# A change to a kernel

A Trainium2 kernel in Tile. Each change is traced through the code before it is run; then its result is given, and at the end why.

## The inputs

From the reference program:

~~~python
D_MODEL = 2048
BATCH = 1
SEQ = 256
DEPTH = 1
PLE_DIM = 256
ATTN_HEADS = 8
ATTN_HEAD_DIM = 128
ATTN_BLOCK = 128
MLSTM_HEADS = 4
MLSTM_QK_DIM = 128
MLSTM_V_DIM = 256
MLSTM_CHUNK = 64
CONV_WIDTH = 4
ATTN_WIDTH = ATTN_HEADS * ATTN_HEAD_DIM
MLSTM_QK_WIDTH = MLSTM_HEADS * MLSTM_QK_DIM
MLSTM_WIDTH = MLSTM_HEADS * MLSTM_V_DIM
MIX_WIDTH = ATTN_WIDTH + MLSTM_WIDTH
D_FF = -(-8 * D_MODEL // (3 * 256)) * 256
IN_WIDTHS = (ATTN_WIDTH, ATTN_WIDTH, ATTN_WIDTH, ATTN_HEADS,
             MLSTM_QK_WIDTH, MLSTM_QK_WIDTH, MLSTM_WIDTH, MLSTM_HEADS, MLSTM_HEADS, MLSTM_WIDTH)
IN_COLS = sum(IN_WIDTHS)
EPS = 1e-6
kernel_name = 'fox_mlstm_parallel_hybrid_block'
_first_inputs = setup_inputs
_narrow_inputs = setup_inputs
~~~

The reference program's inputs, by name, type and shape:

~~~text
x: float32 [1, 256, 2048]
p: float32 [1, 1, 256, 256]
w_norm_mix: float32 [1, 2048]
w_in: float32 [1, 2048, 6160]
fox_f_bias: float32 [1, 8]
q_norm_w: float32 [1, 128]
k_norm_w: float32 [1, 128]
mlstm_conv_w: float32 [1, 4, 1024]
mlstm_conv_b: float32 [1, 1024]
mlstm_i_bias: float32 [1, 4]
mlstm_f_bias: float32 [1, 4]
mlstm_out_norm_w: float32 [1, 1024]
w_out: float32 [1, 2048, 2048]
w_norm_ffn: float32 [1, 2048]
w_ffn_gate: float32 [1, 2048, 5632]
w_ffn_up: float32 [1, 2048, 5632]
w_ffn_down: float32 [1, 5632, 2048]
w_norm_ple: float32 [1, 2048]
w_ple_gate: float32 [1, 2048, 2048]
w_ple_proj: float32 [1, 256, 2048]
w_ple_post_norm: float32 [1, 2048]
~~~

## The kernel

This version passes the check below.

~~~python
from contextlib import ExitStack, contextmanager
import concourse.bass as bass
import concourse.tile as tile
from concourse import mybir
from concourse.masks import make_identity
F32 = mybir.dt.float32
F32R = mybir.dt.float32r
BF16 = mybir.dt.bfloat16
I32 = mybir.dt.int32
AF = mybir.ActivationFunctionType
ALU = mybir.AluOpType
AX = mybir.AxisListType
P = 128
EPS = 1e-6
NEG = -1e30
def block_kernel(ctx, tc, x, p, w_norm_mix, w_in, fox_f_bias, q_norm_w, k_norm_w, conv_w, conv_b,
                 i_bias, f_bias, out_norm_w, w_out, w_norm_ffn, w_gate, w_up, w_down, w_norm_ple,
                 w_ple_gate, w_ple_proj, w_ple_post, out):
    nc = tc.nc
    x, p, out = x[0], p[0, 0], out[0]
    w_in, w_out, w_gate, w_up, w_down = w_in[0], w_out[0], w_gate[0], w_up[0], w_down[0]
    w_ple_gate, w_ple_proj = w_ple_gate[0], w_ple_proj[0]
    D = x.shape[1]
    DFF = w_gate.shape[1]
    KD = D // P
    const = ctx.enter_context(tc.tile_pool(name="const", bufs=1))
    res = ctx.enter_context(tc.tile_pool(name="res", bufs=1))
    act = ctx.enter_context(tc.tile_pool(name="act", bufs=8))
    wpool = ctx.enter_context(tc.tile_pool(name="wpool", bufs=4))
    small = ctx.enter_context(tc.tile_pool(name="small", bufs=2))
    ps = ctx.enter_context(tc.tile_pool(name="ps", bufs=2, space=bass.MemoryType.PSUM))
    ident = const.tile([P, P], F32, name="ident")
    make_identity(nc, ident)
    rows_a = const.tile([16, P], F32, name="rows_a")
    nc.sync.dma_start(out=rows_a, in_=w_norm_mix[0].rearrange("(a c) -> a c", c=P))
    warm = const.tile([P, 1], F32, name="warm")
    nc.vector.memset(warm, 0.0)
    nc.scalar.activation(warm, warm, AF.Copy)
    xres = res.tile([P, 2, D], F32, name="xres")
    x_v = x.rearrange("(b p) k -> p b k", p=P)
    def load_x(c0, c1):
        nc.sync.dma_start(out=xres[:, :, c0:c1], in_=x_v[:, :, c0:c1])
    rows_b = const.tile([82, P], F32, name="rows_b")
    def load_rows_b():
        r0 = 0
        for src in (w_norm_ffn[0], w_norm_ple[0], out_norm_w[0], conv_w[0].rearrange("t c -> (t c)"), conv_b[0],
                    q_norm_w[0], k_norm_w[0]):
            nr = src.shape[0] // P
            nc.gpsimd.dma_start(out=rows_b[r0:r0 + nr, :], in_=src.rearrange("(a c) -> a c", c=P))
            r0 += nr
    gb = const.tile([P, 16], F32, name="gb")
    nc.gpsimd.dma_start(out=gb[:, 0:8], in_=fox_f_bias[0].partition_broadcast(P))
    nc.gpsimd.dma_start(out=gb[:, 8:12], in_=f_bias[0].partition_broadcast(P))
    nc.gpsimd.dma_start(out=gb[:, 12:16], in_=i_bias[0].partition_broadcast(P))
    vec_a = const.tile([P, 16], F32, name="vec_a")
    vec_b = const.tile([P, 82], F32, name="vec_b")
    def load_vec(rows, vec, n):
        t = ps.tile([P, 512], F32, name="tr")
        nc.tensor.transpose(t[:, 0:n], rows, ident[0:n, 0:n])
        nc.vector.tensor_copy(vec, t[:, 0:n])
    v_ffn, v_ple, v_on, v_cw, v_cb = 0, 16, 32, 40, 72
    v_q, v_k = 80, 81
    @contextmanager
    def in_order(engines):
        traced = nc.cur_bb.bb.instructions
        start = len(traced)
        yield
        last = {}
        for ins in list(traced[start:]):
            if ins.engine in engines:
                if ins.engine in last:
                    tc.add_manual_dep(ins, last[ins.engine].name,
                                      mybir.DependencyInfo(mybir.DependencyClass.NoSync, mybir.DependencyReason.DATA),
                                      reason="in_order")
                last[ins.engine] = ins
    def rsqrt(y, ss, scale, shape):
        v = small.tile(shape, F32, name="rs_v")
        t = small.tile(shape, F32, name="rs_t")
        nc.vector.tensor_scalar(v, ss, scale, EPS, ALU.mult, ALU.add)
        nc.vector.tensor_scalar(t.bitcast(I32), v.bitcast(I32), 1, None, ALU.logical_shift_right)
        nc.vector.tensor_scalar(y.bitcast(I32), t.bitcast(I32), -1, 0x5f3759df, ALU.mult, ALU.add)
        for _ in range(3):
            nc.vector.tensor_tensor(t, y, y, op=ALU.mult)
            nc.vector.scalar_tensor_tensor(t, v, -0.5, t, op0=ALU.mult, op1=ALU.mult)
            nc.vector.scalar_tensor_tensor(y, t, 1.5, y, op0=ALU.add, op1=ALU.mult)
    def sumsq(dst, src):
        sq = small.tile([P, 512], BF16, name="sq")
        n = src.shape[-1]
        nc.scalar.activation(sq[:, 0:n], src, AF.Square, accum_out=dst)
    def new_act():
        return (act.tile([P, 4, 256], F32R, name="act_h"), act.tile([P, 4, 256], F32R, name="act_l"))
    def split(dst, k, nk, src, scale=None):
        hi, lo = dst[0][:, k:k + nk, :], dst[1][:, k:k + nk, :]
        if scale is None:
            nc.scalar.copy(hi, src)
            nc.vector.tensor_tensor(lo, src, hi.bitcast(F32), op=ALU.subtract)
        else:
            nc.scalar.activation(hi, src, AF.Copy, scale=scale)
            nc.vector.scalar_tensor_tensor(lo, src, scale, hi.bitcast(F32), op0=ALU.mult, op1=ALU.subtract)
    bg = []
    class Task:
        def __init__(self, steps, after=()):
            self.steps, self.after, self.done = steps, after, False
            bg.append(self)
    def advance(width):
        for t in list(bg):
            if width and all(a.done for a in t.after):
                width -= 1
                if next(t.steps, bg) is bg:
                    t.done = True
                    bg.remove(t)
    def finish():
        while bg:
            advance(2)
    def transpose_in(dst, srcs, k0, scales):
        n = len(scales)
        for j0 in range(0, n, 2):
            if j0:
                yield
            t = ps.tile([P, 2, 256], F32, name="tr")
            for j in range(2):
                for b in range(2):
                    nc.tensor.transpose(t[:, j, b * P:(b + 1) * P], srcs(b, j0 + j), ident)
            if scales[j0] is None:
                split(dst, k0 + j0, 2, t)
            else:
                for j in range(2):
                    split(dst, k0 + j0 + j, 1, t[:, j:j + 1, :], scales[j0 + j])
    def transpose_by_blocks(dst, tmp, srcs, scales):
        for b in range(2):
            src = srcs(b).rearrange("p (k c) -> p k c", c=P)
            for i in range(4):
                yield
                for j in range(4):
                    nc.vector.transpose(tmp[32 * j:32 * j + 32, :, b * P + 32 * i:b * P + 32 * i + 32],
                                        src[32 * i:32 * i + 32, :, 32 * j:32 * j + 32])
        for k in range(0, 4, 2):
            yield
            if scales[k] is None:
                split(dst, k, 2, tmp[:, k:k + 2, :])
            else:
                for j in (k, k + 1):
                    split(dst, j, 1, tmp[:, j:j + 1, :], scales[j])
    def linear(w, acts, c0, n, pieces=None, before=None, load=None, width=2):
        po = [ps.tile([P, 512], F32, name=f"acc{b}") for b in range(2)]
        total = w.shape[0] // P
        if pieces is None:
            step = 1024 // n if n < 512 else 2
            pieces = [(k, min(step, total - k)) for k in range(0, total, step)]
        count = 0
        for kt, nk in pieces:
            if before is None:
                advance(width)
            def piece(name, dt):
                return wpool.tile([P, 1024], dt, name=name)[:, 0:nk * n].rearrange("p (k n) -> p k n", k=nk)
            if load is not None:
                load(kt)
            wr = piece("wr", F32)
            nc.sync.dma_start(out=wr, in_=w[kt * P:(kt + nk) * P, c0:c0 + n].rearrange("(k p) n -> p k n", p=P))
            wh, wl = piece("wh", F32R), piece("wl", F32R)
            nc.scalar.copy(wh, wr)
            nc.vector.tensor_tensor(wl, wr, wh.bitcast(F32), op=ALU.subtract)
            if before is not None:
                before(kt, nk)
            for j in range(nk):
                ah, al = acts[(kt + j) // 4]
                kk = (kt + j) % 4
                count += 1
                for b in range(2):
                    s = slice(b * P, (b + 1) * P)
                    nc.tensor.matmul(po[b][:, 0:n], ah[:, kk, s], wh[:, j, :], start=count == 1, stop=False)
                    nc.tensor.matmul(po[b][:, 0:n], ah[:, kk, s], wl[:, j, :], start=False, stop=False)
                    nc.tensor.matmul(po[b][:, 0:n], al[:, kk, s], wh[:, j, :], start=False, stop=count == total)
        return [t[:, 0:n] for t in po]
    with tc.tile_pool(name="mixp", bufs=1) as mp:
        acts_x = [new_act() for _ in range(4)]
        qs_w = const.tile([P, 1], F32, name="qs_w")
        ss_x = const.tile([P, 2, 4], F32, name="ss_x")
        rstd1 = const.tile([P, 2], F32, name="rstd1")
        x_cols = {0: 0, 1: 256, **{k: 256 + k * 128 for k in range(2, KD - 2, 2)}}
        def x_cols_at(kt):
            if kt in x_cols:
                load_x(x_cols[kt], x_cols[kt] + 256)
        x_pairs = iter(range(0, KD, 2))
        def x_pair():
            k = next(x_pairs, None)
            if k is not None:
                for _ in transpose_in(acts_x[k // 4], lambda b, j: xres[:, b, (k + j) * P:(k + j + 1) * P], k % 4,
                                      [vec_a[:, k + j:k + j + 1] for j in range(2)]):
                    pass
        def x_piece(kt, nk):
            if kt != 1:
                x_pair()
        def x_stats():
            for c in range(4):
                for b in range(2):
                    sumsq(ss_x[:, b, c:c + 1], xres[:, b, c * 512:(c + 1) * 512])
            ssr = small.tile([P, 2], F32, name="ssr")
            nc.vector.tensor_reduce(ssr, ss_x, axis=AX.X, op=ALU.add)
            rsqrt(rstd1, ssr, 1.0 / D, [P, 2])
        tasks = {}
        def params():
            load_rows_b()
            yield
            yield
            load_vec(rows_b, vec_b, 82)
            nc.vector.tensor_scalar(qs_w, vec_b[:, v_q:v_q + 1], float(P) ** -0.5, None, ALU.mult)
        def qk_norm(s, dT, vec):
            ss = small.tile([P, 2, 4], F32, name="ss_qk")
            rr = small.tile([P, 2, 4], F32, name="r_qk")
            for b in range(2):
                for h in range(4):
                    sumsq(ss[:, b, h:h + 1], s[:, b, h * P:(h + 1) * P])
                yield
            rsqrt(rr, ss, 1.0 / P, [P, 2, 4])
            for b in range(2):
                yield
                sv = s[:, b, :].rearrange("p (h d) -> p h d", d=P)
                nc.vector.tensor_tensor(sv, sv, rr[:, b, :].unsqueeze(2).broadcast_to([P, 4, P]), op=ALU.mult)
            for j0 in range(0, 4, 2):
                yield
                t = ps.tile([P, 2, 256], F32, name="tr")
                for j in range(2):
                    for b in range(2):
                        nc.tensor.transpose(t[:, j, b * P:(b + 1) * P], s[:, b, (j0 + j) * P:(j0 + j + 1) * P], ident)
                nc.scalar.activation(dT[:, j0:j0 + 2, :], t, AF.Copy, scale=vec)
        def qk_proj(c0, which, before=None):
            first = [(0, 1), (1, 1)] + [(k, 2) for k in range(2, KD, 2)]
            if before is None:
                po = linear(w_in, acts_x, c0, 512)
            else:
                with in_order((mybir.EngineType.Activation, mybir.EngineType.DVE)):
                    load_vec(rows_a, vec_a, 16)
                    po = linear(w_in, acts_x, c0, 512, before=before, load=x_cols_at, pieces=first)
                    x_stats()
                tasks["params"] = Task(params())
            s = mp.tile([P, 2, 512], F32, name="qs", bufs=2)
            for b in range(2):
                nc.scalar.activation(s[:, b, :], po[b], AF.Copy, scale=rstd1[:, b:b + 1])
            dT = mp.tile([P, 4, 256], F32, name="qkT", bufs=4)
            return dT, Task(qk_norm(s, dT, qs_w if which == "q" else vec_b[:, v_k:v_k + 1]), [tasks["params"]])
        q0 = qk_proj(0, "q", x_piece)
        k0 = qk_proj(1024, "k")
        sA = mp.tile([P, 2, 1032], F32, name="m8", bufs=3)
        sB = mp.tile([P, 2, 1032], F32, name="sB")
        for c in range(3):
            po = linear(w_in, acts_x, 3072 + c * 344, 344)
            for b in range(2):
                nc.scalar.activation(sA[:, b, c * 344:(c + 1) * 344], po[b], AF.Copy, scale=rstd1[:, b:b + 1])
        u = mp.tile([P, 8, 259], F32, name="m8", bufs=3)
        cv = mp.tile([P, 8, 256], F32, name="m8", bufs=3)
        nc.gpsimd.memset(u[:, :, 0:3], 0.0)
        def conv(j0):
            t = ps.tile([P, 2, 256], F32, name="tr")
            for j in range(2):
                for b in range(2):
                    a0 = 8 + (j0 + j) * P
                    nc.tensor.transpose(t[:, j, b * P:(b + 1) * P], sA[:, b, a0:a0 + P], ident)
            nc.scalar.copy(u[:, j0:j0 + 2, 3:259], t)
            for ch in (j0, j0 + 1):
                for tap in range(4):
                    yield
                    if tap == 0:
                        nc.vector.tensor_scalar(cv[:, ch, :], u[:, ch, 0:256], vec_b[:, v_cw + ch:v_cw + ch + 1],
                                                vec_b[:, v_cb + ch:v_cb + ch + 1], ALU.mult, ALU.add)
                    else:
                        k = v_cw + tap * 8 + ch
                        nc.vector.scalar_tensor_tensor(cv[:, ch, :], u[:, ch, tap:tap + 256], vec_b[:, k:k + 1],
                                                       cv[:, ch, :], op0=ALU.mult, op1=ALU.add)
            nc.scalar.activation(u[:, j0:j0 + 2, 0:256], cv[:, j0:j0 + 2, :], AF.Sigmoid)
            yield
            nc.vector.scalar_tensor_tensor(cv[:, j0:j0 + 2, :], u[:, j0:j0 + 2, 0:256],
                                           float(P) ** -0.5 if j0 < 4 else 1.0, cv[:, j0:j0 + 2, :],
                                           op0=ALU.mult, op1=ALU.mult)
        convs = [Task(conv(j0), [tasks["params"]]) for j0 in range(0, 8, 2)]
        for c in range(3):
            po = linear(w_in, acts_x, 4104 + c * 344, 344)
            for b in range(2):
                nc.scalar.activation(sB[:, b, c * 344:(c + 1) * 344], po[b], AF.Copy, scale=rstd1[:, b:b + 1])
        ones = mp.tile([P, P], F32, name="ones")
        Ut = mp.tile([P, P], F32, name="Ut")
        Uc = mp.tile([P, P], F32, name="Uc")
        Un = mp.tile([P, P], F32, name="Un")
        Ch = mp.tile([P, P], F32, name="Ch")
        sel = mp.tile([44, 12, P], F32R, name="sel")
        identb = mp.tile([P, P], BF16, name="identb")
        maskb = mp.tile([P, P], BF16, name="maskb")
        nc.gpsimd.memset(ones, 1.0)
        nc.gpsimd.affine_select(out=Ut, in_=ones, compare_op=ALU.is_ge, fill=0.0, base=0, pattern=[[1, P]],
                                channel_multiplier=-1)
        nc.gpsimd.memset(Ch, -1.0)
        nc.gpsimd.affine_select(out=Ch, in_=Ch, compare_op=ALU.is_ge, fill=0.0, base=63, pattern=[[0, P]],
                                channel_multiplier=-1)
        nc.gpsimd.tensor_tensor(out=Uc, in0=Ut, in1=Ch, op=ALU.add)
        nc.gpsimd.tensor_tensor(out=Un, in0=Ut, in1=ones, op=ALU.subtract)
        nc.gpsimd.memset(maskb, 0.0)
        nc.gpsimd.affine_select(out=maskb, in_=maskb, compare_op=ALU.is_ge, fill=NEG, base=0, pattern=[[-1, P]],
                                channel_multiplier=1)
        make_identity(nc, identb)
        sel0 = mp.tile([44, 12], F32, name="sel0")
        nc.gpsimd.memset(sel0, 0.0)
        for base in (0, -32):
            nc.gpsimd.affine_select(out=sel0, in_=sel0, compare_op=ALU.not_equal, fill=1.0, base=base,
                                    pattern=[[-1, 12]], channel_multiplier=1)
        nc.gpsimd.tensor_copy(sel, sel0.unsqueeze(2).broadcast_to([44, 12, P]))
        z, iz, za, zs, zt, nl = (mp.tile([P, 2, 12], F32, name=n) for n in ("z", "iz", "za", "zs", "zt", "nl"))
        R = mp.tile([44, 384], F32R, name="R")
        ncT = mp.tile([P, 2, 4], F32, name="ncT")
        nBT = mp.tile([P, 2, 4], F32, name="nBT")
        nc.gpsimd.memset(iz, 0.0)
        nc.gpsimd.memset(R.bitcast(F32), 0.0)
        def gates():
            for b in range(2):
                nc.vector.tensor_tensor(z[:, b, 0:8], sA[:, b, 0:8], gb[:, 0:8], op=ALU.add)
                nc.vector.tensor_tensor(z[:, b, 8:12], sB[:, b, 1028:1032], gb[:, 8:12], op=ALU.add)
                nc.vector.tensor_tensor(iz[:, b, 8:12], sB[:, b, 1024:1028], gb[:, 12:16], op=ALU.add)
            nc.vector.scalar_tensor_tensor(za, z, -1.0, z, op0=ALU.mult, op1=ALU.max)
            nc.scalar.activation(za, za, AF.Exp, scale=-1.0)
            yield
            nc.vector.tensor_scalar(zt, za, 2.0, None, ALU.add)
            nc.vector.reciprocal(zt, zt)
            nc.vector.tensor_tensor(zs, za, zt, op=ALU.mult)
            nc.vector.tensor_tensor(za, zs, zs, op=ALU.mult)
            nc.vector.tensor_scalar(zt, za, 1.0 / 15, None, ALU.mult)
            yield
            for d in (13, 11, 9, 7, 5, 3):
                nc.vector.scalar_tensor_tensor(zt, zt, 1.0 / d, za, op0=ALU.add, op1=ALU.mult)
            nc.vector.scalar_tensor_tensor(zs, zt, 1.0, zs, op0=ALU.add, op1=ALU.mult)
            nc.vector.tensor_scalar(zt, z, -1.0, 0.0, ALU.mult, ALU.max)
            nc.vector.scalar_tensor_tensor(nl, zs, 2.0, zt, op0=ALU.mult, op1=ALU.add)
            yield
            pr = ps.tile([P, 512], F32, name="tr")
            for c0, terms in ((0, ((nl, 0, Uc), (iz, 0, ident))),
                              (128, ((nl, 0, Un), (nl, 1, Ch), (iz, 0, ident))),
                              (256, ((nl, 1, Uc), (iz, 1, ident)))):
                for i, (a, b, m) in enumerate(terms):
                    nc.tensor.matmul(pr[0:12, c0:c0 + P], a[:, b, :], m, start=i == 0, stop=i == len(terms) - 1)
            nc.scalar.copy(R[0:12, :], pr[0:12, 0:384])
            nc.vector.tensor_tensor(R[32:44, :], pr[0:12, 0:384], R[0:12, :].bitcast(F32), op=ALU.subtract)
            yield
            pt = ps.tile([P, 512], F32, name="tr")
            for b in range(2):
                nc.tensor.matmul(pt[:, b * 4:b * 4 + 4], Uc, nl[:, b, 8:12], start=True, stop=True)
            nc.tensor.matmul(pt[:, 8:12], Ut, nl[:, 0, 8:12], start=True, stop=True)
            nc.tensor.matmul(pt[:, 12:16], ones, nl[:, 0, 8:12], start=True, stop=False)
            nc.tensor.matmul(pt[:, 12:16], Ut, nl[:, 1, 8:12], start=False, stop=True)
            nc.vector.tensor_copy(ncT, pt[:, 0:8].rearrange("p (b h) -> p b h", b=2))
            nc.vector.tensor_copy(nBT, pt[:, 8:16].rearrange("p (b h) -> p b h", b=2))
        gates_done = Task(gates())
        NK = (P, 2 * P)
        def bias_mms(t, b, h, start):
            r0 = 0 if b == 0 else 128
            nc.tensor.matmul(t[:, b, 0:NK[b]], sel[:, h, :], R[:, r0:r0 + NK[b]], start=start, stop=False)
            nc.tensor.matmul(t[:, b, b * P:(b + 1) * P], identb, maskb, start=False, stop=True)
        def transpose_probs(src):
            t = ps.tile([P, 512], F32, name="tr")
            nc.tensor.transpose(t[:, 0:128], src[:, 0, 0:P], ident)
            nc.tensor.transpose(t[:, 128:256], src[:, 1, 0:P], ident)
            nc.tensor.transpose(t[:, 256:384], src[:, 1, P:2 * P], ident)
            d = mp.tile([P, 384], F32, name="probT", bufs=2)
            nc.scalar.copy(d, t[:, 0:384])
            return d
        ssh = mp.tile([P, 2, 4], F32, name="ssh")
        rh = mp.tile([P, 2, 4], F32, name="rh")
        def mlstm(h):
            pD = ps.tile([P, 2, 256], F32, name="sc")
            for b in range(2):
                bias_mms(pD, b, 8 + h, True)
            pS = ps.tile([P, 2, 256], F32, name="sc")
            for b in range(2):
                nc.tensor.matmul(pS[:, b, 0:NK[b]], cv[:, h, b * P:(b + 1) * P], cv[:, 4 + h, 0:NK[b]], start=True, stop=True)
            mx = small.tile([P, 2], F32, name="mx")
            eb = small.tile([P, 2], F32, name="eb")
            em = small.tile([P, 2], F32, name="em")
            den = small.tile([P, 2], F32, name="den")
            for b in range(2):
                nc.vector.tensor_reduce(mx[:, b:b + 1], pD[:, b, 0:NK[b]], axis=AX.X, op=ALU.max)
            nc.vector.tensor_tensor(mx, mx, ncT[:, :, h], op=ALU.subtract)
            nc.vector.scalar_tensor_tensor(mx, nBT[:, :, h], -1.0, mx, op0=ALU.mult, op1=ALU.max)
            nc.vector.scalar_tensor_tensor(eb, ncT[:, :, h], -1.0, mx, op0=ALU.mult, op1=ALU.subtract)
            nc.scalar.activation(em, mx, AF.Exp, scale=-1.0)
            W = mp.tile([P, 2, 256], F32, name="prob", bufs=2)
            for b in range(2):
                nc.scalar.activation(W[:, b, 0:NK[b]], pD[:, b, 0:NK[b]], AF.Exp, bias=eb[:, b:b + 1])
                nc.vector.scalar_tensor_tensor(W[:, b, 0:NK[b]], pS[:, b, 0:NK[b]], 1.0, W[:, b, 0:NK[b]],
                                               op0=ALU.mult, op1=ALU.mult, accum_out=den[:, b:b + 1])
            nc.vector.scalar_tensor_tensor(den, den, -1.0, den, op0=ALU.mult, op1=ALU.max)
            nc.vector.tensor_tensor(den, den, em, op=ALU.max)
            nc.vector.reciprocal(den, den)
            yield
            WT = transpose_probs(W)
            yield
            ph = ps.tile([P, 2, 256], F32, name="tr")
            vs = slice(h * 256, (h + 1) * 256)
            nc.tensor.matmul(ph[:, 0, :], WT[:, 0:128], sB[:, 0, vs], start=True, stop=True)
            nc.tensor.matmul(ph[:, 1, :], WT[:, 128:256], sB[:, 0, vs], start=True, stop=False)
            nc.tensor.matmul(ph[:, 1, :], WT[:, 256:384], sB[:, 1, vs], start=False, stop=True)
            for b in range(2):
                nc.scalar.activation(hm[:, b, vs], ph[:, b, :], AF.Copy, scale=den[:, b:b + 1])
                sumsq(ssh[:, b, h:h + 1], hm[:, b, vs])
        hm = mp.tile([P, 2, 1024], F32, name="m8", bufs=3)
        def hm_norm():
            rsqrt(rh, ssh, 1.0 / 256, [P, 2, 4])
            yield
        heads = [Task(mlstm(h), [gates_done] + convs) for h in range(4)]
        hm_done = Task(hm_norm(), heads)
        acts_m = [None] * 4
        def attn(h, qT, kT, v):
            t = ps.tile([P, 2, 256], F32, name="sc")
            for b in range(2):
                nc.tensor.matmul(t[:, b, 0:NK[b]], qT[:, h % 4, b * P:(b + 1) * P], kT[:, h % 4, 0:NK[b]], start=True,
                                 stop=False)
                bias_mms(t, b, h, False)
            nm = small.tile([P, 2], F32, name="nm")
            rsum = small.tile([P, 2], F32, name="rsum")
            pb = mp.tile([P, 2, 256], F32, name="prob", bufs=2)
            for b in range(2):
                nc.vector.tensor_reduce(nm[:, b:b + 1], t[:, b, 0:NK[b]], axis=AX.X, op=ALU.max, negate=True)
                nc.scalar.activation(pb[:, b, 0:NK[b]], t[:, b, 0:NK[b]], AF.Exp, bias=nm[:, b:b + 1],
                                     accum_out=rsum[:, b:b + 1])
            nc.vector.reciprocal(rsum, rsum)
            for b in range(2):
                nc.vector.tensor_scalar(pb[:, b, 0:NK[b]], pb[:, b, 0:NK[b]], rsum[:, b:b + 1], None, ALU.mult)
            yield
            pT = transpose_probs(pb)
            yield
            o = ps.tile([P, 1, 256], F32, name="tr")
            vs = slice((h % 4) * P, (h % 4 + 1) * P)
            nc.tensor.matmul(o[:, 0, :], v[:, 0, vs], pT[:, 0:256], start=True, stop=False)
            nc.tensor.matmul(o[:, 0, 128:256], v[:, 1, vs], pT[:, 256:384], start=False, stop=True)
            split(acts_m[h // 4], h % 4, 1, o)
        for half in range(2):
            (qT, q_done), (kT, k_done) = (qk_proj(512, "q"), qk_proj(1536, "k")) if half else (q0, k0)
            po = linear(w_in, acts_x, 2048 + half * 512, 512)
            v = mp.tile([P, 2, 512], F32, name="v", bufs=2)
            for b in range(2):
                nc.scalar.activation(v[:, b, :], po[b], AF.Copy, scale=rstd1[:, b:b + 1])
            acts_m[half] = new_act()
            for h in range(4):
                Task(attn(half * 4 + h, qT, kT, v), [q_done, k_done, gates_done])
        sg = mp.tile([P, 2, 1024], F32, name="m8", bufs=3)
        def gated(c, po):
            for b in range(2):
                nc.scalar.activation(sg[:, b, c * 512:(c + 1) * 512], po[b], AF.Sigmoid, scale=rstd1[:, b:b + 1])
            for b in range(2):
                for h in (2 * c, 2 * c + 1):
                    vs = slice(h * 256, (h + 1) * 256)
                    nc.vector.scalar_tensor_tensor(sg[:, b, vs], hm[:, b, vs], rh[:, b, h:h + 1], sg[:, b, vs],
                                                   op0=ALU.mult, op1=ALU.mult)
            yield
            yield from transpose_in(acts_m[2 + c], lambda b, j: sg[:, b, c * 512 + j * P:c * 512 + (j + 1) * P], 0,
                                    [vec_b[:, v_on + c * 4 + j:v_on + c * 4 + j + 1] for j in range(4)])
        for c in range(2):
            po = linear(w_in, acts_x, 5136 + c * 512, 512)
            acts_m[2 + c] = new_act()
            if c:
                finish()
            Task(gated(c, po), [hm_done])
        def residual(w, acts, voff, name, pieces=None, tmp_pool=None):
            ss = const.tile([P, 2, 4], F32, name="ss_" + name)
            rstd = const.tile([P, 2], F32, name="rstd_" + name)
            def after(c, dst):
                scales = [vec_b[:, voff + c * 4 + j:voff + c * 4 + j + 1] for j in range(4)]
                if tmp_pool is None:
                    yield
                    yield from transpose_in(dst, lambda b, j: xres[:, b, c * 512 + j * P:c * 512 + (j + 1) * P], 0, scales)
                else:
                    tmp = tmp_pool.tile([P, 4, 256], F32, name="gT", bufs=2)
                    yield from transpose_by_blocks(dst, tmp, lambda b: xres[:, b, c * 512:(c + 1) * 512], scales)
                for b in range(2):
                    sumsq(ss[:, b, c:c + 1], xres[:, b, c * 512:(c + 1) * 512])
                if c == 3:
                    ssr = small.tile([P, 2], F32, name="ssr")
                    nc.vector.tensor_reduce(ssr, ss, axis=AX.X, op=ALU.add)
                    rsqrt(rstd, ssr, 1.0 / D, [P, 2])
            nxt = []
            for c in range(4):
                cs = slice(c * 512, (c + 1) * 512)
                po = linear(w, acts, c * 512, 512, pieces=pieces, width=1 if tmp_pool else 2)
                for b in range(2):
                    nc.vector.tensor_tensor(xres[:, b, cs], po[b], xres[:, b, cs], op=ALU.add)
                nxt.append(new_act())
                Task(after(c, nxt[c]))
            return nxt, rstd
        acts_h, rstd2 = residual(w_out, acts_m, v_ffn, "ffn")
    NG = DFF // 512
    with tc.tile_pool(name="ffnp", bufs=1) as fp:
        acts_g = []
        def after_up(dst, gg):
            tmp = fp.tile([P, 4, 256], F32, name="gT", bufs=2)
            yield from transpose_by_blocks(dst, tmp, lambda b: gg[b], [None] * 4)
        for c in range(NG):
            pg = linear(w_gate, acts_h, c * 512, 512, width=1)
            gg = [None, None]
            for b in range(2):
                gg[b] = fp.tile([P, 512], F32, name=f"gg{b}", bufs=2)
                r = rstd2[:, b:b + 1]
                nc.scalar.activation(gg[b], pg[b], AF.Sigmoid, scale=r)
                nc.vector.scalar_tensor_tensor(gg[b], pg[b], r, gg[b], op0=ALU.mult, op1=ALU.mult)
            pu = linear(w_up, acts_h, c * 512, 512, width=1)
            for b in range(2):
                nc.vector.scalar_tensor_tensor(gg[b], pu[b], rstd2[:, b:b + 1], gg[b], op0=ALU.mult, op1=ALU.mult)
            if c < 4:
                acts_g.append(new_act())
            else:
                acts_g.append((fp.tile([P, 4, 256], F32R, name=f"gh{c}"), fp.tile([P, 4, 256], F32R, name=f"gl{c}")))
            Task(after_up(acts_g[c], gg))
        p_sb = fp.tile([P, 512], F32, name="gg0", bufs=2).rearrange("p (b k) -> p b k", b=2)
        nc.sync.dma_start(out=p_sb, in_=p.rearrange("(b p) k -> p b k", p=P))
        acts_p = (fp.tile([P, 2, 256], F32R, name="ph"), fp.tile([P, 2, 256], F32R, name="pl"))
        for _ in transpose_in(acts_p, lambda b, j: p_sb[:, b, j * P:(j + 1) * P], 0, [None] * 2):
            pass
        e = []
        def e_norm():
            ss_e = const.tile([P, 2, 4], F32, name="ss_e")
            rstd_e = const.tile([P, 2], F32, name="rstd_e")
            for c in range(4):
                for b in range(2):
                    sumsq(ss_e[:, b, c:c + 1], e[c][:, b, :])
                yield
            ssr = small.tile([P, 2], F32, name="ssr")
            nc.vector.tensor_reduce(ssr, ss_e, axis=AX.X, op=ALU.add)
            rsqrt(rstd_e, ssr, 1.0 / D, [P, 2])
            for c in range(4):
                cs = slice(c * 512, (c + 1) * 512)
                wpost = fp.tile([P, 512], F32, name="wpost")
                nc.sync.dma_start(out=wpost, in_=w_ple_post[0, cs].partition_broadcast(P))
                for b in range(2):
                    yield
                    nc.vector.scalar_tensor_tensor(e[c][:, b, :], e[c][:, b, :], rstd_e[:, b:b + 1], wpost,
                                                   op0=ALU.mult, op1=ALU.mult)
        def e_chunks():
            for c in range(4):
                po = linear(w_ple_proj, [acts_p], c * 512, 512)
                e.append(act.tile([P, 2, 512], F32, name="act_h"))
                for b in range(2):
                    nc.scalar.copy(e[c][:, b, :], po[b])
            Task(e_norm())
        order = [(k, 2) for k in list(range(16, 4 * NG, 2)) + list(range(0, 16, 2))]
        acts_h3, rstd3 = residual(w_down, acts_g, v_ple, "ple", pieces=order, tmp_pool=fp)
        e_chunks()
        out_v = out.rearrange("(b p) n -> p b n", p=P)
        for c0, n in ((0, 512), (512, 512), (1024, 512), (1536, 256), (1792, 256)):
            cs = slice(c0, c0 + n)
            po = linear(w_ple_gate, acts_h3, c0, n)
            for b in range(2):
                g = fp.tile([P, 512], F32, name=f"gg{b}", bufs=2)[:, 0:n]
                nc.scalar.activation(g, po[b], AF.Sigmoid, scale=rstd3[:, b:b + 1])
                nc.vector.tensor_tensor(g, g, e[c0 // 512][:, b, c0 % 512:c0 % 512 + n], op=ALU.mult)
                nc.vector.tensor_tensor(g, g, xres[:, b, cs], op=ALU.add)
                (nc.scalar if b else nc.sync).dma_start(out=out_v[:, b, cs], in_=g)
_INS = ['x', 'p', 'w_norm_mix', 'w_in', 'fox_f_bias', 'q_norm_w', 'k_norm_w', 'mlstm_conv_w', 'mlstm_conv_b',
        'mlstm_i_bias', 'mlstm_f_bias', 'mlstm_out_norm_w', 'w_out', 'w_norm_ffn', 'w_ffn_gate', 'w_ffn_up',
        'w_ffn_down', 'w_norm_ple', 'w_ple_gate', 'w_ple_proj', 'w_ple_post_norm']
_OUTS = [((1, 256, 2048), 'float32')]
def kernel(**inputs):
    import numpy as _np
    import concourse.bacc as _bacc
    import concourse.tile as _tile
    from concourse import mybir as _mybir
    from concourse.bass_utils import run_bass_kernel_spmd as _run
    nc = _bacc.Bacc("TRN2", target_bir_lowering=False, num_devices=1, dynamic_dma_scratch_size=2048)
    arrays, args = {}, []
    for name in _INS:
        a = _np.ascontiguousarray(inputs[name])
        arrays[f"in_{name}_dram"] = a
        args.append(nc.dram_tensor(f"in_{name}_dram", a.shape, _mybir.dt.from_np(a.dtype), kind="ExternalInput").ap())
    for i, (shape, dtype) in enumerate(_OUTS):
        dt = _mybir.dt.from_np(_np.dtype(dtype))
        args.append(nc.dram_tensor(f"out_{i}_dram", shape, dt, kind="ExternalOutput").ap())
    with _tile.TileContext(nc) as tc, ExitStack() as ctx:
        block_kernel(ctx, tc, *args)
    r = _run(nc, [arrays], core_ids=[0])
    return r.results[0]["out_0_dram"]
~~~

## The check

Each version is built for the chip and then run in the instruction-level simulator with its race detector on. The run must end, and the outputs must be finite and agree with the reference within bounds. A version can fail by a data race, a semaphore race, a deadlock, NaN or inf, wrong values, a read of memory that it has not written, or a refusal by the build. The simulator fills memory that was never written with NaN and refuses most reads of bytes that still belong to an earlier tile. Tile gives a tile its slot at its first write; tiles of one tag take their slots in the order in which the code first writes them, while other ready work may be reordered; a deadlock over slots is found when the kernel is built.

## Change 1, to the kernel above

~~~diff
--- before.py
+++ after.py
@@ -27,6 +27,7 @@
     res = ctx.enter_context(tc.tile_pool(name="res", bufs=1))
     act = ctx.enter_context(tc.tile_pool(name="act", bufs=8))
     wpool = ctx.enter_context(tc.tile_pool(name="wpool", bufs=4))
+    quads = ctx.enter_context(tc.tile_pool(name="quads", bufs=2))
     small = ctx.enter_context(tc.tile_pool(name="small", bufs=2))
     ps = ctx.enter_context(tc.tile_pool(name="ps", bufs=2, space=bass.MemoryType.PSUM))
     ident = const.tile([P, P], F32, name="ident")
@@ -46,12 +47,11 @@
         for src in (w_norm_ffn[0], w_norm_ple[0], out_norm_w[0], conv_w[0].rearrange("t c -> (t c)"), conv_b[0],
                     q_norm_w[0], k_norm_w[0]):
             nr = src.shape[0] // P
-            nc.gpsimd.dma_start(out=rows_b[r0:r0 + nr, :], in_=src.rearrange("(a c) -> a c", c=P))
+            nc.sync.dma_start(out=rows_b[r0:r0 + nr, :], in_=src.rearrange("(a c) -> a c", c=P))
             r0 += nr
+        for c0, src in ((0, fox_f_bias[0]), (8, f_bias[0]), (12, i_bias[0])):
+            nc.sync.dma_start(out=gb[:, c0:c0 + src.shape[0]], in_=src.partition_broadcast(P))
     gb = const.tile([P, 16], F32, name="gb")
-    nc.gpsimd.dma_start(out=gb[:, 0:8], in_=fox_f_bias[0].partition_broadcast(P))
-    nc.gpsimd.dma_start(out=gb[:, 8:12], in_=f_bias[0].partition_broadcast(P))
-    nc.gpsimd.dma_start(out=gb[:, 12:16], in_=i_bias[0].partition_broadcast(P))
     vec_a = const.tile([P, 16], F32, name="vec_a")
     vec_b = const.tile([P, 82], F32, name="vec_b")
     def load_vec(rows, vec, n):
@@ -102,16 +102,16 @@
         def __init__(self, steps, after=()):
             self.steps, self.after, self.done = steps, after, False
             bg.append(self)
-    def advance(width):
-        for t in list(bg):
-            if width and all(a.done for a in t.after):
-                width -= 1
-                if next(t.steps, bg) is bg:
-                    t.done = True
-                    bg.remove(t)
-    def finish():
-        while bg:
-            advance(2)
+        def step(self):
+            if next(self.steps, bg) is bg:
+                self.done = True
+                bg.remove(self)
+    def advance(count):
+        while count and bg:
+            for t in [t for t in bg if all(a.done for a in t.after)][:count]:
+                t.step()
+                count -= 1
+    made_by = {}
     def transpose_in(dst, srcs, k0, scales):
         n = len(scales)
         for j0 in range(0, n, 2):
@@ -126,14 +126,18 @@
             else:
                 for j in range(2):
                     split(dst, k0 + j0 + j, 1, t[:, j:j + 1, :], scales[j0 + j])
-    def transpose_by_blocks(dst, tmp, srcs, scales):
+    def block_transpose(dst, srcs):
         for b in range(2):
             src = srcs(b).rearrange("p (k c) -> p k c", c=P)
             for i in range(4):
                 yield
                 for j in range(4):
-                    nc.vector.transpose(tmp[32 * j:32 * j + 32, :, b * P + 32 * i:b * P + 32 * i + 32],
+                    nc.vector.transpose(dst[32 * j:32 * j + 32, :, b * P + 32 * i:b * P + 32 * i + 32],
                                         src[32 * i:32 * i + 32, :, 32 * j:32 * j + 32])
+    def scratch():
+        return quads.tile([P, 4, 256], F32, name="quad")
+    def split_by_blocks(dst, tmp, srcs, scales):
+        yield from block_transpose(tmp, srcs)
         for k in range(0, 4, 2):
             yield
             if scales[k] is None:
@@ -164,6 +168,8 @@
                 before(kt, nk)
             for j in range(nk):
                 ah, al = acts[(kt + j) // 4]
+                while id(ah) in made_by and not made_by[id(ah)].done:
+                    advance(2)
                 kk = (kt + j) % 4
                 count += 1
                 for b in range(2):
@@ -205,6 +211,8 @@
             yield
             load_vec(rows_b, vec_b, 82)
             nc.vector.tensor_scalar(qs_w, vec_b[:, v_q:v_q + 1], float(P) ** -0.5, None, ALU.mult)
+        def quad(name, bufs):
+            return mp.tile([P, 4, 256], F32, name=name, bufs=bufs)
         def qk_norm(s, dT, vec):
             ss = small.tile([P, 2, 4], F32, name="ss_qk")
             rr = small.tile([P, 2, 4], F32, name="r_qk")
@@ -217,13 +225,9 @@
                 yield
                 sv = s[:, b, :].rearrange("p (h d) -> p h d", d=P)
                 nc.vector.tensor_tensor(sv, sv, rr[:, b, :].unsqueeze(2).broadcast_to([P, 4, P]), op=ALU.mult)
-            for j0 in range(0, 4, 2):
-                yield
-                t = ps.tile([P, 2, 256], F32, name="tr")
-                for j in range(2):
-                    for b in range(2):
-                        nc.tensor.transpose(t[:, j, b * P:(b + 1) * P], s[:, b, (j0 + j) * P:(j0 + j + 1) * P], ident)
-                nc.scalar.activation(dT[:, j0:j0 + 2, :], t, AF.Copy, scale=vec)
+            yield from block_transpose(dT, lambda b: s[:, b, :])
+            yield
+            nc.scalar.activation(dT, dT, AF.Copy, scale=vec)
         def qk_proj(c0, which, before=None):
             first = [(0, 1), (1, 1)] + [(k, 2) for k in range(2, KD, 2)]
             if before is None:
@@ -234,10 +238,10 @@
                     po = linear(w_in, acts_x, c0, 512, before=before, load=x_cols_at, pieces=first)
                     x_stats()
                 tasks["params"] = Task(params())
-            s = mp.tile([P, 2, 512], F32, name="qs", bufs=2)
+            s = quad("qs", 2).rearrange("p (b k) t -> p b (k t)", b=2)
             for b in range(2):
                 nc.scalar.activation(s[:, b, :], po[b], AF.Copy, scale=rstd1[:, b:b + 1])
-            dT = mp.tile([P, 4, 256], F32, name="qkT", bufs=4)
+            dT = quad("qkT", 4)
             return dT, Task(qk_norm(s, dT, qs_w if which == "q" else vec_b[:, v_k:v_k + 1]), [tasks["params"]])
         q0 = qk_proj(0, "q", x_piece)
         k0 = qk_proj(1024, "k")
@@ -251,13 +255,8 @@
         cv = mp.tile([P, 8, 256], F32, name="m8", bufs=3)
         nc.gpsimd.memset(u[:, :, 0:3], 0.0)
         def conv(j0):
-            t = ps.tile([P, 2, 256], F32, name="tr")
-            for j in range(2):
-                for b in range(2):
-                    a0 = 8 + (j0 + j) * P
-                    nc.tensor.transpose(t[:, j, b * P:(b + 1) * P], sA[:, b, a0:a0 + P], ident)
-            nc.scalar.copy(u[:, j0:j0 + 2, 3:259], t)
-            for ch in (j0, j0 + 1):
+            yield from block_transpose(u[:, j0:j0 + 4, 3:259], lambda b: sA[:, b, 8 + j0 * P:8 + (j0 + 4) * P])
+            for ch in range(j0, j0 + 4):
                 for tap in range(4):
                     yield
                     if tap == 0:
@@ -267,12 +266,13 @@
                         k = v_cw + tap * 8 + ch
                         nc.vector.scalar_tensor_tensor(cv[:, ch, :], u[:, ch, tap:tap + 256], vec_b[:, k:k + 1],
                                                        cv[:, ch, :], op0=ALU.mult, op1=ALU.add)
-            nc.scalar.activation(u[:, j0:j0 + 2, 0:256], cv[:, j0:j0 + 2, :], AF.Sigmoid)
-            yield
-            nc.vector.scalar_tensor_tensor(cv[:, j0:j0 + 2, :], u[:, j0:j0 + 2, 0:256],
-                                           float(P) ** -0.5 if j0 < 4 else 1.0, cv[:, j0:j0 + 2, :],
+            yield
+            nc.scalar.activation(u[:, j0:j0 + 4, 0:256], cv[:, j0:j0 + 4, :], AF.Sigmoid)
+            yield
+            nc.vector.scalar_tensor_tensor(cv[:, j0:j0 + 4, :], u[:, j0:j0 + 4, 0:256],
+                                           float(P) ** -0.5 if j0 < 4 else 1.0, cv[:, j0:j0 + 4, :],
                                            op0=ALU.mult, op1=ALU.mult)
-        convs = [Task(conv(j0), [tasks["params"]]) for j0 in range(0, 8, 2)]
+        convs = [Task(conv(j0), [tasks["params"]]) for j0 in (0, 4)]
         for c in range(3):
             po = linear(w_in, acts_x, 4104 + c * 344, 344)
             for b in range(2):
@@ -282,7 +282,7 @@
         Uc = mp.tile([P, P], F32, name="Uc")
         Un = mp.tile([P, P], F32, name="Un")
         Ch = mp.tile([P, P], F32, name="Ch")
-        sel = mp.tile([44, 12, P], F32R, name="sel")
+        sel = mp.tile([44, 12], F32R, name="sel")
         identb = mp.tile([P, P], BF16, name="identb")
         maskb = mp.tile([P, P], BF16, name="maskb")
         nc.gpsimd.memset(ones, 1.0)
@@ -302,7 +302,7 @@
         for base in (0, -32):
             nc.gpsimd.affine_select(out=sel0, in_=sel0, compare_op=ALU.not_equal, fill=1.0, base=base,
                                     pattern=[[-1, 12]], channel_multiplier=1)
-        nc.gpsimd.tensor_copy(sel, sel0.unsqueeze(2).broadcast_to([44, 12, P]))
+        nc.gpsimd.tensor_copy(sel, sel0)
         z, iz, za, zs, zt, nl = (mp.tile([P, 2, 12], F32, name=n) for n in ("z", "iz", "za", "zs", "zt", "nl"))
         R = mp.tile([44, 384], F32R, name="R")
         ncT = mp.tile([P, 2, 4], F32, name="ncT")
@@ -350,7 +350,7 @@
         NK = (P, 2 * P)
         def bias_mms(t, b, h, start):
             r0 = 0 if b == 0 else 128
-            nc.tensor.matmul(t[:, b, 0:NK[b]], sel[:, h, :], R[:, r0:r0 + NK[b]], start=start, stop=False)
+            nc.tensor.matmul(t[:, b, 0:NK[b]], sel[:, h:h + 1].broadcast_to([44, P]), R[:, r0:r0 + NK[b]], start=start, stop=False)
             nc.tensor.matmul(t[:, b, b * P:(b + 1) * P], identb, maskb, start=False, stop=True)
         def transpose_probs(src):
             t = ps.tile([P, 512], F32, name="tr")
@@ -437,7 +437,7 @@
                 nc.scalar.activation(v[:, b, :], po[b], AF.Copy, scale=rstd1[:, b:b + 1])
             acts_m[half] = new_act()
             for h in range(4):
-                Task(attn(half * 4 + h, qT, kT, v), [q_done, k_done, gates_done])
+                made_by[id(acts_m[half][0])] = Task(attn(half * 4 + h, qT, kT, v), [q_done, k_done, gates_done])
         sg = mp.tile([P, 2, 1024], F32, name="m8", bufs=3)
         def gated(c, po):
             for b in range(2):
@@ -447,26 +447,18 @@
                     vs = slice(h * 256, (h + 1) * 256)
                     nc.vector.scalar_tensor_tensor(sg[:, b, vs], hm[:, b, vs], rh[:, b, h:h + 1], sg[:, b, vs],
                                                    op0=ALU.mult, op1=ALU.mult)
-            yield
-            yield from transpose_in(acts_m[2 + c], lambda b, j: sg[:, b, c * 512 + j * P:c * 512 + (j + 1) * P], 0,
-                                    [vec_b[:, v_on + c * 4 + j:v_on + c * 4 + j + 1] for j in range(4)])
+            yield from split_by_blocks(acts_m[2 + c], scratch(), lambda b: sg[:, b, c * 512:(c + 1) * 512],
+                                       [vec_b[:, v_on + c * 4 + j:v_on + c * 4 + j + 1] for j in range(4)])
         for c in range(2):
             po = linear(w_in, acts_x, 5136 + c * 512, 512)
             acts_m[2 + c] = new_act()
-            if c:
-                finish()
-            Task(gated(c, po), [hm_done])
-        def residual(w, acts, voff, name, pieces=None, tmp_pool=None):
+            made_by[id(acts_m[2 + c][0])] = Task(gated(c, po), [hm_done])
+        def residual(w, acts, voff, name, pieces=None, tmp=None):
             ss = const.tile([P, 2, 4], F32, name="ss_" + name)
             rstd = const.tile([P, 2], F32, name="rstd_" + name)
             def after(c, dst):
                 scales = [vec_b[:, voff + c * 4 + j:voff + c * 4 + j + 1] for j in range(4)]
-                if tmp_pool is None:
-                    yield
-                    yield from transpose_in(dst, lambda b, j: xres[:, b, c * 512 + j * P:c * 512 + (j + 1) * P], 0, scales)
-                else:
-                    tmp = tmp_pool.tile([P, 4, 256], F32, name="gT", bufs=2)
-                    yield from transpose_by_blocks(dst, tmp, lambda b: xres[:, b, c * 512:(c + 1) * 512], scales)
+                yield from split_by_blocks(dst, tmp(), lambda b: xres[:, b, c * 512:(c + 1) * 512], scales)
                 for b in range(2):
                     sumsq(ss[:, b, c:c + 1], xres[:, b, c * 512:(c + 1) * 512])
                 if c == 3:
@@ -476,19 +468,18 @@
             nxt = []
             for c in range(4):
                 cs = slice(c * 512, (c + 1) * 512)
-                po = linear(w, acts, c * 512, 512, pieces=pieces, width=1 if tmp_pool else 2)
+                po = linear(w, acts, c * 512, 512, pieces=pieces, width=1 if pieces else 2)
                 for b in range(2):
                     nc.vector.tensor_tensor(xres[:, b, cs], po[b], xres[:, b, cs], op=ALU.add)
                 nxt.append(new_act())
-                Task(after(c, nxt[c]))
+                made_by[id(nxt[c][0])] = Task(after(c, nxt[c]))
             return nxt, rstd
-        acts_h, rstd2 = residual(w_out, acts_m, v_ffn, "ffn")
+        acts_h, rstd2 = residual(w_out, acts_m, v_ffn, "ffn", tmp=scratch)
     NG = DFF // 512
     with tc.tile_pool(name="ffnp", bufs=1) as fp:
         acts_g = []
         def after_up(dst, gg):
-            tmp = fp.tile([P, 4, 256], F32, name="gT", bufs=2)
-            yield from transpose_by_blocks(dst, tmp, lambda b: gg[b], [None] * 4)
+            yield from split_by_blocks(dst, scratch(), lambda b: gg[b], [None] * 4)
         for c in range(NG):
             pg = linear(w_gate, acts_h, c * 512, 512, width=1)
             gg = [None, None]
@@ -504,7 +495,7 @@
                 acts_g.append(new_act())
             else:
                 acts_g.append((fp.tile([P, 4, 256], F32R, name=f"gh{c}"), fp.tile([P, 4, 256], F32R, name=f"gl{c}")))
-            Task(after_up(acts_g[c], gg))
+            made_by[id(acts_g[c][0])] = Task(after_up(acts_g[c], gg))
         p_sb = fp.tile([P, 512], F32, name="gg0", bufs=2).rearrange("p (b k) -> p b k", b=2)
         nc.sync.dma_start(out=p_sb, in_=p.rearrange("(b p) k -> p b k", p=P))
         acts_p = (fp.tile([P, 2, 256], F32R, name="ph"), fp.tile([P, 2, 256], F32R, name="pl"))
@@ -537,7 +528,7 @@
                     nc.scalar.copy(e[c][:, b, :], po[b])
             Task(e_norm())
         order = [(k, 2) for k in list(range(16, 4 * NG, 2)) + list(range(0, 16, 2))]
-        acts_h3, rstd3 = residual(w_down, acts_g, v_ple, "ple", pieces=order, tmp_pool=fp)
+        acts_h3, rstd3 = residual(w_down, acts_g, v_ple, "ple", pieces=order, tmp=scratch)
         e_chunks()
         out_v = out.rearrange("(b p) n -> p b n", p=P)
         for c0, n in ((0, 512), (512, 512), (1024, 512), (1536, 256), (1792, 256)):
~~~

### Trace

1. The hunks, in diff order.
 - New pool `quads` (SBUF, 2 buffers).
 - `load_rows_b` moves from gpsimd to sync and takes over the three `gb` loads.
 - `Task.step`, a new `advance(count)`, no `finish`, and a new dict `made_by`.
 - `transpose_by_blocks` becomes `block_transpose` plus `split_by_blocks`; `scratch()` gives tag `quad`.
 - `linear` gets a `while ... advance(2)` before its matmuls.
 - `qk_norm` and `conv` transpose on VectorE; conv works on groups of 4 channels. `qs` and `qkT` come from `quad(name, bufs)`.
 - `sel` shrinks to [44, 12] and is broadcast inside the matmul.
 - attn, gated, after and after_up tasks register in `made_by`; `gT` goes, and `residual` takes `tmp`.

2. `gb` loads. `load_rows_b` names `gb` as a closure variable, assigned before `params()` first runs, so the name exists. The sources have 8, 4 and 4 elements and fill columns 0:8, 8:12 and 12:16. The reader is `gates()`, whose task is created after the sB projections. `params` takes its first step in piece 0 of the k0 projection, so the write is traced before the read. These are plain copies without a cast, which the Trainium skill (DMA page) allows from SP. Closed.

3. Can `advance` spin? `while count and bg` never ends if no task is ready. Every `after` list names tasks created earlier, so the head of `bg` has only finished predecessors. It is always ready, and every generator is finite. Closed by `all(a.done for a in t.after)` over creation order.

4. Step counts, as `next` calls. params: 3. qk_norm: 2+2+8+1 yields, so 14. conv: 8+16+2 yields, so 27. gates: 5. head and attn: 3 each. hm_norm: 2. gated, after and after_up: 8+2 yields, so 11. A 512-wide or 344-wide projection over 16 k-tiles has 8 pieces, so 16 steps at width 2.

5. Tasks run by hand.
 - k0 projection: params 3, Qn 13. First sA projection: Qn ends, and Kn takes its 14 steps by piece 8.
 - Three sB projections: 48 steps, 24 for each conv.
 - v0: convs end in pieces 1 to 3. Gates take 2, 2 and 1 in pieces 4 to 6, with h0 step 1 in piece 6. Then h0 2 and h1 1; then h0 3 and h1 2.
 - Next q projection: (h1 3, h2 1), (h2 2, h3 1), (h2 3, h3 2), (h3 3, a0 1), (hm, a0 2), (hm, a0 3), (a1 1, a2 1), (a1 2, a2 2).
 - k projection: a1 and a2 end; a3 runs three steps beside Qn', which reaches 11.
 - v1: Qn' ends with Kn' at 3; Kn' then reaches 13.
 - First gate projection: Kn' ends, then a4 to a7 run and end in piece 7.

6. Could a head starting in front of an attn task take a `prob` slot whose release is traced later? That would cross the `prob` and `tr` orders. By step 5 the convs are done before any attn task exists, and at most two tasks hold a live `prob` or `probT`. When a0 writes its tile, h3 has passed its transposes. Closed.

7. Does dropping `finish()` let `po` of gated(0) outlive its accumulator slot? gated(0) is created with `bg` empty and hm_norm done. The second gate projection gives 16 steps against 11, so gated(0) ends there. gated(1) reads its `po` in the first `advance` of w_out, before w_out's first matmul. The two buffers of `acc0` and `acc1` always rotate onto tiles already read.

8. `qs` slots: the third `qs` write follows the q projection of half 1, and Qn ended long before. The fourth needs k0's tile, also finished. `m8` is first written in the order sA, u, cv, hm, sg. hm follows the last sA reads because heads wait on `[gates_done] + convs`. sg follows hm_done, when u is dead. Closed.

9. `made_by` holds only the last attn of each half. Could an earlier head be unfinished? All four have the same dependencies and length, and `[:count]` takes them in list order, so h=3 never overtakes h=2. Ids are keys, but `acts_m`, `nxt` and `acts_g` keep the tiles alive, so no id is reused.

10. The residual stages.
 - w_out: gated(1) ends in piece 6, before kt=12 uses it. Each of after(0) to after(2) gets 16 steps.
 - The first w_gate at width 1 has 7 steps when kt=12 arrives; the `while` completes after(3), rsqrt included, before `rstd2` is read.
 - after_up has 16 steps per round. DFF is 5632, so w_down has 22 pieces; acts_g[10] is needed at piece 13, after 13 steps.
 - after(3) of w_down: e_chunks gives 8 steps. Three pieces of the first w_ple_gate finish it beside e_norm 1 to 3, and five more give 10. e_norm needs 13, so it completes before the first read of `e`.
 - `act_h`: e0 to e3 are first written before acts_h3[3]. Three earlier acts_h3 tiles plus five make 8 slots, and acts_h and acts_g 0 to 3 are dead by then.

11. Block transposes. dst block `[32j, k, b*P+32i]` takes src block `[32i, k, 32j]`, which gives feature on partitions and token on the free axis, as before. `u[:, j0:j0+4, 3:259]` starts 12 bytes in, a multiple of 4, and has k stride 259. The 3-byte-column pad at 0:3 (three elements) is written by gpsimd; sigmoid overwrites it only after all 16 tap steps. The source sA slice has k stride 128. `qs` viewed as "p b (k t)" is contiguous, so [P, 2, 512] holds. One input each means the two-input quadrant hang of the Trainium skill (VectorE page) does not apply.

12. Scale. `activation(dT, dT, AF.Copy, scale=vec)` writes in place over the same elements. `vec` is a [128, 1] operand by feature, which is the partition axis after the transpose. conv's factor is applied for j0=0 (channels 0 to 3) and not for j0=4, matching the old `j0 < 4`.

13. `sel[:, h:h + 1].broadcast_to([44, P])` is a stationary operand with dim 0 on partitions and a step of 0 over 128 columns. Row r of the old sel held sel0[r, h] in every column, so the values match. The copy into the F32R tile still precedes. The Trainium skill (TensorE page) gives fast weight load a column step range that includes 0, and names no ban on a repeated source; a refusal in the builder for float32r remains conceivable.

14. Space, mix phase, bytes per partition: const 2336, xres 16384, act 65536, wpool 49152, quads 8192, small 2752, sum 144352. mixp: qs 8192, qkT 16384, m8 24864, sB 8256, five masks 2560, sel and sel0 128, bf16 pair 512, gate tiles 576, R 1536, four small 128, prob 4096, probT 3072, v 8192, sum 78496. Total 222848. With the 2048-byte scratch set in `Bacc`, about 227,200 remain. It fits by about 4,300.

15. Correction to step 11: the pad is three fp32 columns, 12 bytes. Pool lifetime: after(3) outlives mixp but uses only xres, quads, act, small and const, all outer.

16. Weighing: no ordering, slot or value fault was met. The riskiest new access is the zero-step stationary operand, closed for values by the identical rows of the old `sel`; next is the task pacing without `finish`, closed by `made_by` and the counts of steps 7 and 10. The forecast is a pass, with a small chance of a build refusal.

Verdict before the run: it passes the check (chance of passing: 83 in 100).

### Result

The version passed the check.

## Why change 1 passed

A near version read memory that it had not written, or went out of bounds:

~~~text
RuntimeError: Attempt to read data for sbuf tensor act_h_3212 (id: 532) accessed memory that's uninitialized
~~~

From that version to this one:

~~~diff
--- before.py
+++ after.py
@@ -103,14 +103,14 @@
             self.steps, self.after, self.done = steps, after, False
             bg.append(self)
-    def advance(width):
-        for t in list(bg):
-            if width and all(a.done for a in t.after):
-                width -= 1
-                if next(t.steps, bg) is bg:
-                    t.done = True
-                    bg.remove(t)
-    def finish():
-        while bg:
-            advance(2)
+        def step(self):
+            if next(self.steps, bg) is bg:
+                self.done = True
+                bg.remove(self)
+    def advance(count):
+        while count and bg:
+            for t in [t for t in bg if all(a.done for a in t.after)][:count]:
+                t.step()
+                count -= 1
+    made_by = {}
     def transpose_in(dst, srcs, k0, scales):
         n = len(scales)
@@ -169,4 +169,6 @@
             for j in range(nk):
                 ah, al = acts[(kt + j) // 4]
+                while id(ah) in made_by and not made_by[id(ah)].done:
+                    advance(2)
                 kk = (kt + j) % 4
                 count += 1
@@ -436,5 +438,5 @@
             acts_m[half] = new_act()
             for h in range(4):
-                Task(attn(half * 4 + h, qT, kT, v), [q_done, k_done, gates_done])
+                made_by[id(acts_m[half][0])] = Task(attn(half * 4 + h, qT, kT, v), [q_done, k_done, gates_done])
         sg = mp.tile([P, 2, 1024], F32, name="m8", bufs=3)
         def gated(c, po):
@@ -451,7 +453,5 @@
             po = linear(w_in, acts_x, 5136 + c * 512, 512)
             acts_m[2 + c] = new_act()
-            if c:
-                finish()
-            Task(gated(c, po), [hm_done])
+            made_by[id(acts_m[2 + c][0])] = Task(gated(c, po), [hm_done])
         def residual(w, acts, voff, name, pieces=None, tmp=None):
             ss = const.tile([P, 2, 4], F32, name="ss_" + name)
@@ -473,5 +473,5 @@
                     nc.vector.tensor_tensor(xres[:, b, cs], po[b], xres[:, b, cs], op=ALU.add)
                 nxt.append(new_act())
-                Task(after(c, nxt[c]))
+                made_by[id(nxt[c][0])] = Task(after(c, nxt[c]))
             return nxt, rstd
         acts_h, rstd2 = residual(w_out, acts_m, v_ffn, "ffn", tmp=scratch)
@@ -496,5 +496,5 @@
             else:
                 acts_g.append((fp.tile([P, 4, 256], F32R, name=f"gh{c}"), fp.tile([P, 4, 256], F32R, name=f"gl{c}")))
-            Task(after_up(acts_g[c], gg))
+            made_by[id(acts_g[c][0])] = Task(after_up(acts_g[c], gg))
         p_sb = fp.tile([P, 512], F32, name="gg0", bufs=2).rearrange("p (b k) -> p b k", b=2)
         nc.sync.dma_start(out=p_sb, in_=p.rearrange("(b p) k -> p b k", p=P))
~~~

The weak place is task pacing. `split_by_blocks` makes `gated` and `after` take 11 `next` calls, where `gated` took 3, and a tile of `acts` is written only in the last two.

The near version kept the old `advance`, which gives each ready task at most one step per call. After `finish()` `gated(1)` stands alone. The first w_out projection reads `acts_m[3]` at kt=12, its seventh piece, after 7 calls out of 11. No split has been issued, so the matmul reads an `act_h` tile without a write. This fits "accessed memory that's uninitialized"; the message does not name the tile's role, so `acts_m[3]` is likely. By the same count `acts_h[3]` would be read after 4 calls of `after(3)` (not run).

Two lines prevent it here. `while count and bg` gives a lone task both steps, so `gated(1)` ends in six pieces. In the first w_gate, at width 1, `after(3)` has only 7 calls at kt=12; `while id(ah) in made_by and not made_by[id(ah)].done:` issues the rest, and so also writes `rstd2`.

The rule comes from the code and the message: the Python order must issue the write before the read.

The trace in hindsight. The forecast was right. Steps 7 and 10 decided it: `gated(1)` needs 11 calls and gets 12 in six pieces, and the `while` supplies the four that `after(3)` still lacks. Step 16 ranked the zero-step operand above this pacing, though the near run broke on pacing.

The recounted totals hold: 16 calls per eight-piece projection at width 2, 13 for `e_norm`, 222848 bytes, about 4,300 spare. Step 11's "3-byte-column pad" is false: it is three fp32 columns, 12 bytes, as step 15 corrected.

The result settles step 13's doubt about a builder refusal, which rested on a guess; for the chip that operand is not run.

To carry over. When a change splits a background task into more steps, recount the calls it receives before the first read of its output, including when it runs alone and at width 1, and look for a guard that forces completion.
